# A change to a kernel

A Trainium2 kernel in raw Bass. Each change is traced through the code before it is run; then its result is given, and at the end why.

## The inputs

From the reference program:

~~~python
D_MODEL = 1024
BATCH = 1
SEQ = 256
DEPTH = 2
GRID_W = 64
MEM_LEN = 256
HEAD_DIM = 64
DA_HEADS = 4
DA_VDIM = 2 * HEAD_DIM
DA_QK = DA_HEADS * 2 * HEAD_DIM
DA_V = DA_HEADS * DA_VDIM
Q_BLOCK = 128
NA_HEADS = 8
NA_W = NA_HEADS * HEAD_DIM
NA_WIN_ROWS = 8
NA_WIN_COLS = 16
NA_QCOLS = 16
NA_KCOLS = 32
SC_W = 512
SC_K = 3
N_BRANCH = 3
BRANCH_W = 512
IN_SPLITS = (DA_QK, DA_QK, DA_V, NA_W, NA_W, NA_W, SC_W, SC_W, SC_W, N_BRANCH * D_MODEL)
IN_COLS = 7680
XA_HEADS = 4
XA_DIM = D_MODEL // XA_HEADS
D_FF = 2816
FFN_K = 3
ROPE_THETA = 10000.0
LN_EPS = 1e-5
D_MIX = D_MODEL
GLA_HEADS = 4
GLA_DK = 64
GLA_DV = 128
GLA_QK = GLA_HEADS * GLA_DK
GLA_WIDTH = GLA_HEADS * GLA_DV
GLA_LOWRANK = 16
GLA_TAU = 16.0
GLA_CHUNK = 64
SSD_HEADS = 8
SSD_HEADDIM = 64
SSD_WIDTH = SSD_HEADS * SSD_HEADDIM
SSD_GROUPS = 2
SSD_STATE = 64
SSD_BC = SSD_GROUPS * SSD_STATE
SSD_CONV = 4
SSD_CONV_DIM = SSD_WIDTH + 2 * SSD_BC
SSD_CHUNK = 128
D_FF_2 = 3584
N_EXPERTS = 8
TOP_K = 2
EPS = 1e-6
def setup_inputs(seed=0):
    out = dict(first_inputs(seed))
    for name, value in second_inputs(seed + 1).items():
        if name != "x":
            out[name + "_2"] = value
    return out
def setup_inputs(seed=0):
    import zlib
    import numpy as np
    out = dict(_drawn_inputs(seed))
    spreads = {}
    factors = {'lam_q1': 3.766,
     'lam_q2': 4.191,
     'lam_k2': 5.825,
     'subln_g': 8.0,
     'rpb': 8.0,
     'ffn_conv_b': 7.385,
     'norm1_w_2': 3.745,
     'gla_a_b_2': 5.076,
     'gla_norm_w_2': 8.0,
     'conv_b_2': 6.269,
     'ssd_norm_w_2': 26.762,
     'norm2_w_2': 3.473,
     'final_norm_w_2': 23.072,
     'd_skip_2': 30.057}
    for name, (base, spread) in spreads.items():
        noise = np.random.default_rng([zlib.crc32(name.encode()), seed]).standard_normal(out[name].shape)
        drawn = base * np.exp(spread * noise) if base else spread * noise
        out[name] = __import__('jax').numpy.asarray(drawn.astype(out[name].dtype))
    for name, factor in factors.items():
        out[name] = (out[name] * factor).astype(out[name].dtype)
    return out
~~~

## The kernel

This version passes the check below. Parts that the changes do not touch are left out, as marked.

~~~python
import math
from contextlib import ExitStack, contextmanager
import numpy as np
import concourse.bass as bass
from concourse import mybir
F32 = mybir.dt.float32
F32R = mybir.dt.float32r
ALU = mybir.AluOpType
ACT = mybir.ActivationFunctionType
AX = mybir.AxisListType
P = 128
TOK = 256
D = 1024
KD = D // P
DEPTH = 2
ALPHA = (2.0 * DEPTH) ** 0.25
SLOTS = 9
CH = 2048
CW = CH // KD
FF1, FF2 = 2816, 3584
EXPERTS = 8
# ... lines 22 to 30 left out
FIRST = {(kind, s): 2 * n for n, (kind, s) in enumerate(EXPERT_PARTS)}
NEG = -1.0e30
CHUNKS = 62
SLOT_OF = (4, 3, 1, 0)
# ... lines 35 to 37 left out
class Follow:
    def __init__(self, eng, own, given=()):
        self.eng, self.own, self.last = eng, own, own
        self.here, self.followed = {s.name: 1 for s in given}, set()
    def now(self, sem):
        return self.here.get(sem.name, 0)
    def bump(self, sem, by=1):
        self.followed.add(sem.name)
        self.here[sem.name] = self.here.get(sem.name, 0) + by
    def next(self, sem, by=1):
        self.bump(sem, by)
        return self.now(sem)
    def count(self, sem):
        self.last = sem if sem is not None else self.own
        self.bump(self.last)
        return self.last
# ... lines 54 to 105 left out
def program(nc, io):
    w_in, w_branch, w_mix, xa_q, xa_kv, xa_o, ffn_in, ffn_out = (
        io[n] for n in ("w_in", "w_branch", "w_mix_out", "xa_q", "xa_kv", "xa_o", "ffn_w_in", "ffn_w_out"))
    with ExitStack() as ctx:
        def sb(name, *shape, dt=F32):
            return ctx.enter_context(nc.sbuf_tensor(name, [P, *shape], dt))
        def in_scope(scope, name, *shape, dt=F32):
            return scope.enter_context(nc.sbuf_tensor(name, [P, *shape], dt))
        def sem(name):
            return ctx.enter_context(nc.semaphore(name))
        def tiles(ap, k):
            return ap.rearrange("p (k t) -> p k t", k=k)
        def spread(ap, k):
            return ap.rearrange("p (o t) -> p o t", o=1).broadcast_to([P, k, ap.shape[1]])
        with ExitStack() as twin:
# ... lines 121 to 126 stand in the diff
        bias = work[:, 0:3072].rearrange("p (h j c) -> p h j c", h=8, j=6)
        with ExitStack() as twin:
# ... lines 129 to 136 stand in the diff
        conva, silu, act = (flat[:, i * 1024:(i + 1) * 1024].rearrange("p (b j t) -> p b j t", b=2, j=2) for i in range(3))
        scores = sb("scores", 2, 512)
        probs = sb("probs", 2, 512)
        const = sb("const", C_ALL)
        ones = sb("ones", P)
        zeros = sb("zeros", 512, dt=mybir.dt.bfloat16)
        par = sb("par", A_ALL)
        par2 = [par[:, l * B_ALL:(l + 1) * B_ALL] for l in range(DEPTH)]
        std = sb("std", TOK)
        peak = sb("peak", 2, 2)
        total = sb("total", 2, 2)
        lam = sb("lam", 8)
        ffp = sb("ffp", 8)
        eln = sb("eln", 24)
# ... lines 151 to 159 left out
        picks = sb("picks", EXPERTS + 1, 4)
# ... lines 161 to 164 left out
        with ExitStack() as loads:
# ... lines 166 to 169 left out
            with ExitStack() as twin:
                _, qb_hi, qb_lo, _, hc_hi, hc_lo, qa_hi, qa_lo = (in_scope(twin, n, k, TOK, dt=F32R) for n, k in (
                    ("under_q", 12), ("qb_hi", 4), ("qb_lo", 4), ("under_v", 12), ("hc_hi", 4), ("hc_lo", 4), ("qa_hi", 4), ("qa_lo", 4)))
            with ExitStack() as twin:
                _, mem_hi, mem_lo = (in_scope(twin, n, k, TOK, dt=F32R) for n, k in (("under_mem", 32), ("mem_hi", KD), ("mem_lo", KD)))
            with ExitStack() as twin:
                _, out_hi, _, out_lo = (in_scope(twin, n, k, TOK, dt=F32R) for n, k in (
                    ("under_out", 44), ("out_hi", 4), ("between_out", 4), ("out_lo", 4)))
            with ExitStack() as mixer:
                qa, ka, qb, gb, gc, hc = (in_scope(mixer, n, 4, TOK) for n in ("qa", "ka", "qb", "gb", "gc", "hc"))
                va, vb = (in_scope(mixer, n, 2, 512) for n in ("va", "vb"))
                qhalf = [[in_scope(mixer, f"qhalf{a}{m}", 4, TOK) for m in range(2)] for a in range(2)]
                probsT = in_scope(mixer, "probsT", 2, 2, 2, TOK)
            with ExitStack() as ffns:
                w_hi = in_scope(ffns, "w_hi", DEPTH_HI, CH, dt=F32R)
# ... lines 185 to 191 stand in the diff
        def mixer_place(l, i):
            return DEPTH * CHUNKS + MIXER_CHUNKS * l + i, SLOT_OF[(i + 2) % 4], mixer_highs[l][i % 3], KD * (NARROW if i == 3 else CW)
        def out_side(t, low):
            return (out_hi, out_lo)[low][:, t - 4, :] if t >= 4 else xs[low][:, t, :]
# ... lines 196 to 202 left out
        banks = ctx.enter_context(nc.psum_tensor("bank", [P, 8, 512], F32))
        bank = [banks[:, b, :] for b in range(8)]
# ... lines 205 to 215 left out
        cumr, ecum = flat[:, 0:CH], flat[:, 5120:6144]
        zt = ka[:, 2:4, :]
        seg = flat[:, CH:2 * CH].rearrange("p (c h t) -> p c h t", c=2, h=8)
        xw = kb[:, 0:2, :].rearrange("p k t -> p (k t)")
# ... lines 220 to 224 left out
        xn = tiles(flat[:, 0:CH], 2)
        xn_pieces = flat[:, 0:CH].rearrange("p (j a h c) -> p j a h c", j=2, a=2, h=2)
# ... lines 227 to 235 stand in the diff
        w_loaded = [sem(f"w_loaded{s}") for s in range(6)]
        w_used = [sem(f"w_used{s}") for s in range(6)]
        bank_full = [sem(f"bank_full{b}") for b in range(8)]
        bank_free = [sem(f"bank_free{b}") for b in range(8)]
        tensor_step, vector_step, scalar_step, pool_step = (sem(n + "_step") for n in ("tensor", "vector", "scalar", "pool"))
# ... lines 241 to 264 left out
        gather_full, gather_hi, gather_free = sem("gather_full"), sem("gather_hi"), sem("gather_free")
# ... lines 266 to 273 left out
        back_full, back_free, result_full, result_free, part_taken, ye_ready, share_full = (sem(n) for n in (
            "back_full", "back_free", "result_full", "result_free", "part_taken", "ye_ready", "share_full"))
        pair_exp, pair_ready, route_in, chosen_ready, crowd_ready, select_ready = (sem(n) for n in (
            "pair_exp", "pair_ready", "route_in", "chosen_ready", "crowd_ready", "select_ready"))
        chunk_hi, chunk_lo, chunk_done, src_ready, src_hi, src_lo = (
            sem(n) for n in ("chunk_hi", "chunk_lo", "chunk_done", "src_ready", "src_hi", "src_lo"))
# ... lines 280 to 326 left out
        def _(sp):
# ... lines 328 to 400 left out
        def _(pool):
# ... lines 402 to 445 left out
        def _(pe):
            f = Follow(pe, tensor_step, free)
            spent = []
            def mm(out, lhsT, rhs, start, stop, done=None, **kw):
                ins = nc.tensor.matmul(out, lhsT, rhs, start=start, stop=stop, **kw)
                if done is not None:
                    ins.then_inc(f.count(done), 1)
                elif spent:
                    ins.then_inc(f.count(w_used[spent.pop()]), 1)
# ... lines 455 to 466 left out
            def three(b, i, x, k=KD, turned=False, order=None, before=None, mixer=False):
                count, at, high = mixer_place(l, i)[0:3] if mixer else (CHUNKS * l + i, SLOT_OF[i % 4], highs[i % 3])
# ... lines 469 to 493 left out
            def narrow(b):
                count, at, high, n = mixer_place(l, 3)
# ... lines 496 to 562 left out
            def ffn(which, n, cover=None, summed_pair=None):
# ... lines 564 to 571 left out
                def first():
                    i, hi, lo = halves(KD)
# ... lines 574 to 587 left out
                def up(p, step):
                    for o, full in ((0, gate_full[p]), (1, up_full[p])):
# ... lines 590 to 592 left out
                        i, hi, lo = halves(KD)
# ... lines 594 to 601 left out
                def down(p, step):
# ... lines 603 to 605 left out
                    i, hi, lo = halves(2)
# ... lines 607 to 788 left out
            for l in range(DEPTH):
# ... lines 790 to 921 left out
                def out_part(n, tops):
                    count, at, high, _ = mixer_place(l, 12 + n)
# ... lines 924 to 939 left out
                pe.wait_ge(src_lo, 8 * DEPTH + 2 * l + 1)
                for n in range(2):
                    out_part(n, (4, 5, 6, 7))
                pe.wait_ge(src_lo, 8 * DEPTH + 2 * l + 2)
# ... lines 944 to 955 left out
                else:
# ... lines 957 to 976 left out
                    mm(bank[0][:, 8:16], every, chosen[:, 0, :], False, True)
                    mm(bank[0][:, 16:24], every, chosen[:, 0, :], True, False)
# ... lines 979 to 993 stand in the diff
                    def widen(e, kind, step, b, fresh=False):
                        for i in range(2):
# ... lines 996 to 1005 stand in the diff
                        for j in range(ETILES):
                            ins = nc.tensor.transpose(both[:, j, :], eact[:, j * P:(j + 1) * P], ident)
                        ins.then_inc(f.count(turned), 1)
                    def down(e, step):
                        pe.wait_ge(eact_ready, f.next(eact_ready))
                        for i in range(2):
                            tops = range(2 * i, 2 * i + 2)
                            hi, lo = part(e, FIRST["down", step] + i, 2)
                            for t in tops:
                                for x, w, last in ((eact_hi, hi, False), (eact_hi, lo, False), (eact_lo, hi, True)):
                                    for n in range(2):
                                        end = (step, t) == (STEPS - 1, ETILES - 1) and last
                                        mm(bank[4 + n][:, :], x[:, t, :], w[:, t - 2 * i, n * 512:(n + 1) * 512],
                                           (step, t) == (0, 0) and w is hi and x is eact_hi, end,
                                           part_done if last and (t, n) == (tops[-1], 1) else None)
                    def result():
                        for n in range(2):
                            pe.wait_ge(part_taken, f.next(part_taken))
                        for q in (2, 3, 0, 1):
                            for j in range(2):
                                k = 2 * q + j
                                for y in (ye_hi, ye_lo):
                                    mm(bank[4 + q][:, j * TOK:(j + 1) * TOK], y[:, k * P:(k + 1) * P], back[:, :], y is ye_hi, y is ye_lo,
                                       result_full if j and y is ye_lo else None)
                    def results_taken(n):
                        pe.wait_ge(result_free, f.now(result_free) + n)
                    def experts():
                        pe.wait_ge(select_ready, f.next(select_ready))
                        for b in range(2, 8):
                            taken(b)
                        gather()
                        shares(0)
# ... lines 1038 to 1044 stand in the diff
                            for step in range(1, STEPS):
                                pe.wait_ge(gate_silu, f.next(gate_silu))
                                widen(e, "gate", step, 0)
# ... lines 1048 to 1050 left out
                                widen(e, "up", step, 2)
                                if e and step == 1:
                                    results_taken(4)
                                    f.bump(result_free, 4)
                                down(e, step - 1)
# ... lines 1056 to 1066 stand in the diff
                        pe.wait_ge(back_free, f.next(back_free))
                        result()
                        f.bump(result_free, 4)
# ... lines 1070 to 1083 left out
        def _(dve):
# ... lines 1085 to 1087 left out
            def pairs(b):
                return tiles(bank[b][:, :], 2)
            def take(b, dst, src=None):
                dve.wait_ge(bank_full[b], f.next(bank_full[b]))
                v.tensor_copy(dst, pairs(b) if src is None else src).then_inc(f.count(bank_free[b]), 1)
            def norm_centre(at=5):
                dve.wait_ge(mean_ready, f.next(mean_ready))
                for q in range(4):
                    y = yT[:, 2 * q:2 * q + 2, :]
                    v.tensor_tensor(y, y, spread(bank[at][:, 0:TOK], 2), ALU.subtract).then_inc(f.count(centred), 1)
            def low_part(l, i):
                n, at = (4 if 30 <= i < 42 else 8) * CW, SLOT_OF[i % 4]
                dve.wait_ge(chunk_hi, CHUNKS * l + i + 1)
                v.tensor_tensor(ring_low[:, at, 0:n], ring(at)[:, 0:n], highs[i % 3][:, 0:n].bitcast(F32), ALU.subtract).then_inc(chunk_lo, 1)
            def mixer_low(l, i):
                count, at, high, n = mixer_place(l, i)
                dve.wait_ge(chunk_hi, count + 1)
                dve.wait_ge(chunk_lo, count)
                v.tensor_tensor(ring_low[:, at, 0:n], ring(at)[:, 0:n], high[:, 0:n].bitcast(F32), ALU.subtract).then_inc(chunk_lo, 1)
            def normed(src, gains, biases=None, halves=(x_hi, x_lo), covered=None):
                hi, lo = halves
# ... lines 1109 to 1116 left out
                for q in range(4 if biases is not None else 0):
                    dve.wait_ge(x_hi_ready, f.next(x_hi_ready))
                    for k in (2 * q, 2 * q + 1):
                        v.scalar_tensor_tensor(lo[:, k, :], yT[:, k, :], biases[:, k:k + 1], hi[:, k, :].bitcast(F32),
                                               ALU.add, ALU.subtract).then_inc(f.count(x_lo_ready if k % 2 else vector_step), 1)
# ... lines 1122 to 1139 left out
            def lows(gains, biases, out_of, halves):
                hi, lo = halves
                for q in range(4):
# ... lines 1143 to 1151 left out
                    part = slice(2 * q, 2 * q + 2)
                    v.tensor_tensor(lo[:, part, :], xT[:, part, :], hi[:, part, :].bitcast(F32), ALU.subtract).then_inc(f.count(x_lo_ready), 1)
# ... lines 1154 to 1168 left out
            def peaks(u, scale, add=None):
# ... lines 1170 to 1172 left out
                if add is None:
                    v.tensor_scalar(s, pairs(b), -scale, None, ALU.mult).then_inc(f.count(bank_free[b]), 1)
                else:
                    v.scalar_tensor_tensor(s, pairs(b), -scale, add, ALU.mult, ALU.subtract).then_inc(f.count(bank_free[b]), 1)
# ... lines 1177 to 1193 left out
            def split_low(which, i, n, order=None):
                dve.wait_ge(ffn_hi, ffn_base[which] + (i if order is None else order) + 1)
                if i == 3 * n - 1:
                    dve.wait_ge(ffn_done, ffn_base[which] + i + 2 - DEPTH_HI)
                v.tensor_tensor(ffn_low(i, n), ring(ffn_slot(i, n)), w_hi[:, i % DEPTH_HI, :].bitcast(F32), ALU.subtract).then_inc(ffn_lo, 1)
            def dense(which, form, n, first, folds):
# ... lines 1200 to 1202 left out
                def finish(p, i):
                    dve.wait_ge(up_full[p], f.next(up_full[p]))
                    dve.wait_ge(silu_ready[p], f.next(silu_ready[p]))
                    v.tensor_tensor(act[:, p, :, :], silu[:, p, :, :], pairs(2 * p + 1), ALU.mult).then_inc(f.count(product_ready[p]), 1)
                    dve.wait_ge(act_hi_ready[p], f.next(act_hi_ready[p]))
                    v.tensor_tensor(act_lo[:, p, :, :], act[:, p, :, :], act_hi[:, p, :, :].bitcast(F32), ALU.subtract).then_inc(f.count(act_ready[p]), 1)
# ... lines 1209 to 1216 left out
            for l in range(DEPTH):
                with f.trip(LAYERS[l]):
                    def mix_lambda():
# ... lines 1220 to 1226 left out
                        v.scalar_tensor_tensor(lam[:, 4:5], lam[:, 3:4], lam[:, 2:3], par[:, A_LAM0:A_LAM0 + 1],
                                               ALU.subtract, ALU.subtract).then_inc(f.count(vector_step), 1)
# ... lines 1229 to 1373 left out
                    for h in range(4):
                        b, part = 2 + h % 2, slice(2 * h, 2 * h + 2)
# ... lines 1376 to 1445 left out
            for l in range(DEPTH):
# ... lines 1447 to 1497 left out
                v.scalar_tensor_tensor(zt, zt, 0.0, tiles(scores[:, 0, :], 2), ALU.min, ALU.subtract).then_inc(f.count(decay_out), 1)
# ... lines 1499 to 1505 left out
                v.scalar_tensor_tensor(wtail, cumt[:, 16:24], float(D), cumt[:, 0:8], ALU.mult, ALU.subtract).then_inc(f.count(vector_step), 1)
                for q in range(4):
                    if q == 2:
# ... lines 1509 to 1511 left out
                        v.tensor_tensor(scores[:, 1, :].rearrange("p (n c) -> p n c", c=64), run[:, :, 63:64].broadcast_to([P, 8, 64]), run,
                                        ALU.subtract).then_inc(f.count(cum_ready), 1)
# ... lines 1514 to 1520 left out
                    for i in range(4):
                        c, h = q // 2, 4 * (q % 2) + i
                        v.scalar_tensor_tensor(seg[:, c, h, :], cum[:, i * P:(i + 1) * P], cumt[:, 8 * c + h:8 * c + h + 1],
                                               const[:, C_BAN:C_BAN + P], ALU.subtract, ALU.add).then_inc(
# ... lines 1525 to 1535 left out
                for t in range(2):
                    dve.wait_ge(bank_full[2 + t], f.next(bank_full[2 + t]))
                    v.tensor_tensor(tiles(vb[:, t, :], 8), tiles(bank[2 + t][:, :], 8),
                                    dt[:, 8 * t:8 * t + 8].rearrange("p (h o) -> p h o", o=1).broadcast_to([P, 8, 64]), ALU.mult).then_inc(f.count(bank_free[2 + t]), 1)
                take(1, btok, bank[1][:, 0:P])
                dve.wait_ge(bank_full[0], f.next(bank_full[0]))
                for m in range(2):
                    v.tensor_scalar(ktok[m], pairs(0), half[m], None, ALU.mult).then_inc(f.count(bank_free[0] if m else vector_step), 1)
                mixer_low(l, 9)
                allow = const[:, C_DIAG:C_DIAG + P].bitcast(mybir.dt.uint32)
                for a in range(2):
                    dve.wait_ge(bank_full[2 + a], f.next(bank_full[2 + a]))
                    v.copy_predicated(att[:, a, :, :], spread(allow, 4), tiles(bank[2 + a][:, :], 4)).then_inc(f.count(bank_free[2 + a]), 1)
# ... lines 1549 to 1552 left out
                for c in range(2):
                    for g in range(2):
                        s = seg[:, c, 4 * g:4 * g + 4, :]
                        v.tensor_tensor(s, s, spread(bank[1][:, (2 * c + g) * P:(2 * c + g + 1) * P], 4), ALU.mult).then_inc(f.count(bank_free[1] if (c, g) == (1, 1) else vector_step), 1)
# ... lines 1557 to 1561 left out
                for j in range(2):
                    dve.wait_ge(bank_full[4 + j], f.next(bank_full[4 + j]))
                    for n in range(3):
# ... lines 1565 to 1570 left out
                        ins.then_inc(f.count(bank_free[4 + j] if n == 2 else vector_step), 1)
# ... lines 1572 to 1578 left out
                for j in range(2):
                    dve.wait_ge(bank_full[2 + j], f.next(bank_full[2 + j]))
                    for i in range(2):
                        t = 2 * j + i
                        v.scalar_tensor_tensor(merged[:, 4 + t, :], qb[:, t, :], p2[:, B_DS + t:B_DS + t + 1], pairs(2 + j)[:, i, :],
                                               ALU.mult, ALU.add).then_inc(f.count(bank_free[2 + j] if i else vector_step), 1)
# ... lines 1585 to 1593 left out
                for j in range(2):
                    dve.wait_ge(bank_full[4 + j], f.next(bank_full[4 + j]))
                    v.scalar_tensor_tensor(merged[:, 2 * j:2 * j + 2, :], merged[:, 2 * j:2 * j + 2, :], p2[:, B_GN:B_GN + 1], pairs(4 + j),
                                           ALU.mult, ALU.mult).then_inc(f.count(bank_free[4 + j]), 1)
# ... lines 1598 to 1603 left out
                def out_low(t):
                    dve.wait_ge(src_hi, 12 * DEPTH + 2 * l + (1 if t else 2))
                    hi, lo = (out_hi, out_lo) if t else (xs[0][:, 0:4, :], xs[1][:, 0:4, :])
                    v.tensor_tensor(lo[:, :, :], merged[:, t:t + 4, :], hi[:, :, :].bitcast(F32), ALU.subtract).then_inc(src_lo, 1)
                for j in range(2):
                    dve.wait_ge(gates_in, f.next(gates_in))
                    m = merged[:, 2 * j:2 * j + 2, :]
                    v.tensor_tensor(m, m, gb[:, 2 * j:2 * j + 2, :], ALU.mult).then_inc(f.count(merged_ready if j else bank_free[3]), 1)
# ... lines 1612 to 1626 left out
                else:
# ... lines 1628 to 1635 left out
                    v.tensor_tensor(pair[:, 0:2], b2[:, :, 1], b2[:, :, 0], ALU.subtract).then_inc(f.count(route_in), 1)
                    dve.wait_ge(f.last, f.now(f.last))
                    v.tensor_copy(placef, place[:, :]).then_inc(f.count(vector_step), 1)
                    v.memset(picks[:, EXPERTS:EXPERTS + 1, :], 0.0).then_inc(f.count(vector_step), 1)
# ... lines 1640 to 1643 left out
                    for t in range(2):
                        v.tensor_scalar(chosen[:, t, :], number, placef[:, 8 * t:8 * t + 1], None, ALU.is_equal).then_inc(f.count(vector_step), 1)
                    dve.wait_ge(f.last, f.now(f.last))
                    for t in range(2):
                        v.scalar_tensor_tensor(chosen[:, t, :], number, placef[:, 8 * t + 1:8 * t + 2], chosen[:, t, :],
                                               ALU.is_equal, ALU.add).then_inc(f.count(chosen_ready if t else vector_step), 1)
# ... lines 1650 to 1655 left out
                    dve.wait_ge(f.last, f.now(f.last))
                    for t in range(2):
                        v.tensor_scalar(route[:, t, :], number, placef[:, 8 * t:8 * t + 1], pair[:, 2 + t:3 + t], ALU.is_equal, ALU.mult).then_inc(f.count(vector_step), 1)
# ... lines 1659 to 1664 stand in the diff
                    v.tensor_reduce(crowd[:, 0:1], bank[0][:, 16:24], AX.X, ALU.max).then_inc(f.count(bank_free[0]), 1)
                    dve.wait_ge(f.last, f.now(f.last))
                    v.tensor_scalar(crowded[:, :], crowd[:, 0:1], float(P), None, ALU.is_gt).then_inc(f.count(crowd_ready), 1)
                    def low(e, c):
                        h = (e * len(PARTS) + c) % DEPTH_HI
                        dve.wait_ge(part_hi, f.next(part_hi))
                        v.tensor_tensor(ew_lo[:, h, :], ring(c % 6), ew_hi[:, h, :].bitcast(F32),
                                        ALU.subtract).then_inc(w_used[c % 6], 1)
                    def form(c):
                        dve.wait_ge(part_done, c)
                        dve.wait_ge(gate_silu, f.next(gate_silu))
                        v.scalar_tensor_tensor(eact, esilu, share, bank[2], ALU.mult, ALU.mult).then_inc(f.count(turn_ready), 1)
                    def finish():
# ... lines 1678 to 1692 stand in the diff
                            at = slice(n * 512, (n + 1) * 512)
                            v.tensor_tensor(ye_lo[:, at], bank[4 + n], ye_hi[:, at].bitcast(F32), ALU.subtract).then_inc(part_taken, 1)
                    def results(banks_of):
                        dve.wait_ge(result_free, f.now(result_free))
                        for q in banks_of:
# ... lines 1698 to 1708 stand in the diff
                            for c, (kind, step, i) in enumerate(PARTS):
                                for s in range(STEPS):
                                    if c == FIRST["up", s] + 5:
                                        form(base + FIRST["up", s] + 2)
                                if e or c >= ahead:
                                    low(e, c)
# ... lines 1715 to 1719 left out
                                    results((2, 3))
                                if e and c == FIRST["up", 0] + 6:
                                    results((0, 1))
# ... lines 1723 to 1731 stand in the diff
                    def last_norm():
                        dve.wait_ge(std_ready, f.next(std_ready))
# ... lines 1734 to 1738 left out
                        f.bump(vector_step, 4)
                    experts(2)
                    last_norm()
                    with dve.If(dve.value_load(crowded[0:1, 0:1], min_val=0, max_val=1) > 0):
                        v.tensor_scalar(picks[:, :, 0:2], picks[:, :, 0:2], -float(P), None, ALU.add).then_inc(f.count(vector_step), 1)
# ... lines 1744 to 1755 left out
        def _(eng):
            f = Follow(eng, scalar_step, free)
            a = nc.scalar
            def take(b, dst, src=None):
                eng.wait_ge(bank_full[b], f.next(bank_full[b]))
                a.copy(dst, tiles(bank[b][:, :], 2) if src is None else src).then_inc(f.count(bank_free[b]), 1)
            def split_high(which, i, n):
# ... lines 1763 to 1766 left out
                a.copy(w_hi[:, i % DEPTH_HI, :], ring(s)).then_inc(ffn_hi, 1)
            loads = [0] * 6
            def high_part(l, i):
# ... lines 1770 to 1776 left out
                a.copy(highs[i % 3][:, 0:n], ring(at)[:, 0:n]).then_inc(chunk_hi, 1)
            def mixer_high(l, i):
                count, at, high, n = mixer_place(l, i)
# ... lines 1780 to 1787 left out
                a.copy(high[:, 0:n], ring(at)[:, 0:n]).then_inc(chunk_hi, 1)
# ... lines 1789 to 1837 left out
            def dense(which, silu_of, n, first, folds):
# ... lines 1839 to 1842 left out
                def finish(p, i):
# ... lines 1844 to 1847 left out
                    a.copy(act_hi[:, p, :, :], act[:, p, :, :]).then_inc(f.count(act_hi_ready[p]), 1)
# ... lines 1849 to 1872 left out
            for l in range(DEPTH):
                with f.trip(LAYERS[l]):
# ... lines 1875 to 1882 left out
                    for u in range(18):
                        if u < 16:
                            exps(u)
                        for k in fills(u):
                            b, i, c = 6 + k % 2, k % 2, 6 + k
                            if k < 2:
                                eng.wait_ge(bank_full[b], f.next(bank_full[b]))
                                for m in range(2):
                                    a.activation(qhalf[1][m][:, 2 * i:2 * i + 2, :], tiles(bank[b][:, :], 2), ACT.Copy,
                                                 scale=half[m]).then_inc(f.count(bank_free[b] if m else scalar_step), 1)
# ... lines 1893 to 1921 left out
                    def mix_high(n):
                        part = slice(2 * n, 2 * n + 2)
# ... lines 1924 to 1961 left out
                    def out_high(h):
                        b = 2 + h % 2
                        eng.wait_ge(bank_full[b], f.now(bank_full[b]) + LAYERS[l][f"bank_full{b}"] - 2 + h // 2)
                        a.copy(xs[0][:, 2 * h:2 * h + 2, :], tiles(bank[b][:, :], 2)).then_inc(src_hi, 1)
# ... lines 1966 to 2000 left out
            for l in range(DEPTH):
# ... lines 2002 to 2006 left out
                def conv_first(c):
# ... lines 2008 to 2011 left out
                    for i in range(2):
# ... lines 2013 to 2015 left out
                        ins.then_inc(conv_raw if i else bank_free[c], 1)
# ... lines 2017 to 2046 left out
                a.activation(flat[:, CH:2 * CH], flat[:, CH:2 * CH], ACT.Exp).then_inc(f.count(scalar_step), 1)
# ... lines 2048 to 2052 left out
                for j in range(2):
                    eng.wait_ge(bank_full[j], f.next(bank_full[j]))
                    a.copy(merged[:, 2 * j:2 * j + 2, :], tiles(bank[j][:, :], 2))
                    a.activation(osq[:, 2 * j:2 * j + 2, :], tiles(bank[j][:, :], 2), ACT.Square).then_inc(bank_free[j], 1)
# ... lines 2057 to 2069 left out
                a.activation(std[:, 4:12], bank[4][:, 0:8], ACT.Sqrt, bias=eps2, scale=1.0 * D // P).then_inc(f.count(normed_std), 1)
# ... lines 2071 to 2074 left out
                a.copy(out_hi[:, :, :], merged[:, 4:8, :]).then_inc(src_hi, 1)
# ... lines 2076 to 2080 left out
                a.copy(xs[0][:, 0:4, :], merged[:, 0:4, :]).then_inc(src_hi, 1)
# ... lines 2082 to 2088 left out
                else:
                    def high(e, c, done):
                        if done > 0:
                            eng.wait_ge(part_done, done)
                        eng.wait_ge(ffn_loaded[c % 6], f.next(ffn_loaded[c % 6], 16))
                        a.copy(ew_hi[:, (e * len(PARTS) + c) % DEPTH_HI, :], ring(c % 6)).then_inc(f.count(part_hi), 1)
                    biased(yT, mods[:, l, 24:32], x_pieces, x_pieces)
                    high(0, 0, 0)
                    high(0, 1, 0)
# ... lines 2098 to 2112 stand in the diff
                    def outputs():
                        for n in range(2):
# ... lines 2115 to 2123 stand in the diff
                            base = f.now(part_done)
                            for c, (kind, step, i) in enumerate(PARTS):
                                if e or c >= ahead:
                                    high(e, c, base + c + 1 - DEPTH_HI)
                                if e and c == DEPTH_HI - 1:
                                    outputs()
                                for s in range(STEPS):
                                    if c == FIRST["gate", s] + 5:
                                        if s:
                                            finish()
                                        form()
# ... lines 2135 to 2143 stand in the diff
                        eng.wait_ge(part_done, f.now(part_done))
                        outputs()
                    def last_norm(turns):
                        for n, q in enumerate((2, 3, 0, 1)):
                            eng.wait_ge(result_free, 4 * EXPERTS * (turns + 1) - 2 + n)
# ... lines 2149 to 2246 left out
~~~

## The check

Each version is built for the chip and then run in the instruction-level simulator with its race detector on. The run must end, and the outputs must be finite and agree with the reference within bounds. A version can fail by a data race, a semaphore race, a deadlock, NaN or inf, wrong values, a read of memory that it has not written, or a refusal by the build. The simulator fills memory that was never written with NaN and refuses most reads of bytes that still belong to an earlier tile.

## Change 1, to the kernel above

~~~diff
--- before.py
+++ after.py
@@ -121,6 +121,8 @@
             ring_low = in_scope(twin, "ring_low", 6, CH, dt=F32R)
         ring_head = sb("ring_head", 6, CH)
         xT = sb("xT", KD, TOK)
+        with ExitStack() as twin:
+            _, rows_hi = (in_scope(twin, n, 2, D, dt=F32R) for n in ("under_rows", "rows_hi"))
         work = sb("work", 2 * CH)
         yT = tiles(work[:, 0:CH], KD)
         merged = tiles(work[:, CH:2 * CH], KD)
@@ -129,8 +131,11 @@
             ye_lo, ye_hi = (in_scope(twin, n, D, dt=F32R) for n in ("ye_lo", "ye_hi"))
         memT = sb("memT", KD, TOK)
         with ExitStack() as twin:
-            _, back = (in_scope(twin, n, k * TOK, dt=F32R) for n, k in (("under_back", 2), ("back", 1)))
+            select = in_scope(twin, "select", 2, TOK, dt=F32R)
+            back = in_scope(twin, "back", TOK, dt=F32R)
         kb = sb("kb", 4, TOK)
+        with ExitStack() as twin:
+            _, gathered_hi, gathered_lo = (in_scope(twin, n, KD, TOK, dt=F32R) for n in ("under_gathered", "gathered_hi", "gathered_lo"))
         gates = sb("gates", 24, TOK)
         flat = gates[:, :, :].rearrange("p n t -> p (n t)")
         squares = tiles(flat[:, 0:CH], KD)
@@ -185,7 +190,7 @@
                 x_hi, x_lo = (in_scope(ffns, n, KD, TOK, dt=F32R) for n in ("x_hi", "x_lo"))
                 act_hi, act_lo = (in_scope(ffns, n, 2, 2, TOK, dt=F32R) for n in ("act_hi", "act_lo"))
         ew_hi, ew_lo = (sb(n, DEPTH_HI, CH, dt=F32R) for n in ("ew_hi", "ew_lo"))
-        xe_hi, xe_lo = (sb(n, KD, P, dt=F32R) for n in ("xe_hi", "xe_lo"))
+        rows_lo = sb("rows_lo", 2, D, dt=F32R)
         eact_hi, eact_lo = (sb(n, ETILES, P, dt=F32R) for n in ("eact_hi", "eact_lo"))
         highs = [chunk_high[:, :], ring_low[:, 5, :], ring_low[:, 2, :]]
         mixer_highs = [[highs[0], highs[1], highs[2]], [highs[0], highs[2], highs[1]]]
@@ -227,9 +232,9 @@
         mix_banks, xa_banks, ffn_banks = (((4, 5), (6, 7)), (4, 6, 5, 7)), (((4, 5), (6, 7)), (2, 3, 4, 5)), (((0, 1), (3, 4)), (5, 6, 7, 4))
         def feature(k, out_of):
             return bank[out_of[k // 2]][:, (k % 2) * TOK:(k % 2 + 1) * TOK]
-        htok = work[:, CH:2 * CH].rearrange("p (t d) -> p t d", t=2)
         share = small[:, 57:58]
-        select, weigh = (tiles(kb[:, i, :], 2) for i in range(2))
+        weigh = tiles(kb[:, 3, :], 2)
+        gather_order = [(0, 0, 2), (1, 0, 3), (0, 1, 7), (1, 1, 2), (0, 2, 3), (1, 2, 7), (0, 3, 2), (1, 3, 3)]
         esilu, eact = flat[:, 0:EC], flat[:, 1024:1024 + EC]
         both = tiles(bank[6], ETILES)
         slots = const[:, C_IOTA:C_IOTA + P]
@@ -979,15 +984,21 @@
                     mm(bank[0][:, 16:24], every, chosen[:, 1, :], False, True, bank_full[0])
                     idle_products(4, 1)
                     def gather():
-                        for q in range(2):
-                            for i in range(4):
+                        his, los = f.now(gather_hi), f.now(gather_free)
+                        for n, (low, q, b) in enumerate(gather_order):
+                            if n in (3, 5, 7):
+                                pe.wait_ge(gather_hi, his + (n - 1) // 2)
+                            elif n in (4, 6):
+                                pe.wait_ge(gather_free, los + (n - 2) // 2)
+                            for i in range(2):
                                 for t in range(2):
-                                    k = 4 * q + i
-                                    mm(bank[2 + q][:, i * P:(i + 1) * P], htok[:, t, k * P:(k + 1) * P], select[:, t, :],
-                                       t == 0, t == 1, gather_full if (i, t) == (3, 1) else None)
+                                    k = 2 * q + i
+                                    mm(bank[b][:, i * TOK:(i + 1) * TOK], (rows_hi, rows_lo)[low][:, t, k * P:(k + 1) * P], select[:, t, :],
+                                       t == 0, t == 1, gather_full if (i, t) == (1, 1) else None)
                     def shares(e):
                         for t in range(2):
-                            mm(bank[1][:, 0:1], select[:, t, :], picks[:, e, 2 + t:3 + t], t == 0, t == 1, share_full if t else None)
+                            chosen_by = select[:, t, (e % 2) * P:(e % 2 + 1) * P].bitcast(F32)
+                            mm(bank[1][:, 0:1], chosen_by, picks[:, e, 2 + t:3 + t], t == 0, t == 1, share_full if t else None)
                     def part(e, c, k):
                         pe.wait_ge(w_used[c % 6], f.next(w_used[c % 6]))
                         return [tiles(t[:, (e * len(PARTS) + c) % DEPTH_HI, :], k) for t in (ew_hi, ew_lo)]
@@ -996,10 +1007,12 @@
                             hi, lo = part(e, FIRST[kind, step] + i, WK)
                             for k in range(WK):
                                 t = WK * i + k
-                                if fresh and t % 4 == 0:
+                                if fresh and t % 2 == 0:
+                                    pe.wait_ge(gather_hi, f.next(gather_hi))
                                     pe.wait_ge(gather_free, f.next(gather_free))
-                                for x, w, last in ((xe_hi, hi, False), (xe_hi, lo, False), (xe_lo, hi, True)):
-                                    mm(bank[b][:, :], x[:, t, :], w[:, k, :], t == 0 and w is hi and x is xe_hi, t == KD - 1 and last,
+                                mine = slice((e % 2) * P, (e % 2 + 1) * P)
+                                for x, w, last in ((gathered_hi, hi, False), (gathered_hi, lo, False), (gathered_lo, hi, True)):
+                                    mm(bank[b][:, :], x[:, t, mine], w[:, k, :], t == 0 and w is hi and x is gathered_hi, t == KD - 1 and last,
                                        part_done if last and k == WK - 1 else None)
                     def turn():
                         pe.wait_ge(turn_ready, f.next(turn_ready))
@@ -1038,7 +1051,7 @@
                         for e in range(EXPERTS):
                             if e:
                                 pe.wait_ge(back_free, f.next(back_free))
-                            widen(e, "gate", 0, 0, True)
+                            widen(e, "gate", 0, 0, e % 2 == 0)
                             widen(e, "up", 0, 2)
                             if e:
                                 result()
@@ -1056,11 +1069,11 @@
                             pe.wait_ge(gate_silu, f.next(gate_silu))
                             turn()
                             pe.wait_ge(select_ready, f.next(select_ready))
-                            if e < EXPERTS - 1:
-                                gather()
                             for t in range(2):
                                 ins = nc.tensor.transpose(bank[0][:, t * P:(t + 1) * P], weigh[:, t, :], ident)
                             ins.then_inc(f.count(back_full), 1)
+                            if e % 2 and e < EXPERTS - 1:
+                                gather()
                             if e < EXPERTS - 1:
                                 shares(e + 1)
                             down(e, STEPS - 1)
@@ -1659,6 +1672,12 @@
                         v.tensor_scalar(second[:, t, :], number, placef[:, 8 * t + 1:8 * t + 2], pair[:, 4 + t:5 + t], ALU.is_equal, ALU.mult).then_inc(f.count(vector_step), 1)
                     dve.wait_ge(f.last, f.now(f.last))
                     v.tensor_tensor(picks[:, 0:EXPERTS, 2:4].rearrange("p e t -> p t e"), route[:, :, :], second[:, :, :], ALU.add).then_inc(f.count(vector_step), 1)
+                    for q in range(4):
+                        part = slice(512 * (q % 2), 512 * (q % 2) + 512)
+                        f.bump(bank_full[4 + q])
+                        dve.wait_ge(src_hi, 14 * DEPTH + q + 1)
+                        v.tensor_tensor(rows_lo[:, q // 2, part], bank[4 + q], rows_hi[:, q // 2, part].bitcast(F32),
+                                        ALU.subtract).then_inc(f.count(bank_free[4 + q]), 1)
                     dve.wait_ge(bank_full[0], f.next(bank_full[0]))
                     v.tensor_tensor(picks[:, 0:EXPERTS, 0:2].rearrange("p e t -> p t e"), tiles(bank[0][:, 0:16], 2), chosen[:, :, :],
                                     ALU.mult).then_inc(f.count(vector_step), 1)
@@ -1678,15 +1697,20 @@
                         dve.wait_ge(eact_hi_ready, f.next(eact_hi_ready))
                         v.tensor_tensor(eact_lo[:, :, :], both, eact_hi[:, :, :].bitcast(F32), ALU.subtract).then_inc(f.count(eact_ready), 1)
                     def gathered(q):
-                        dve.wait_ge(gather_hi, f.next(gather_hi))
-                        ks = slice(4 * q, 4 * q + 4)
-                        v.tensor_tensor(xe_lo[:, ks, :], tiles(bank[2 + q][:, :], 4), xe_hi[:, ks, :].bitcast(F32),
-                                        ALU.subtract).then_inc(f.count(gather_free), 1)
+                        dve.wait_ge(gather_full, f.next(gather_full, 2))
+                        v.tensor_copy(gathered_lo[:, 2 * q:2 * q + 2, :], pairs((3, 2, 7, 3)[q])).then_inc(f.count(gather_free), 1)
+                    def chosen_pair(e):
+                        for t in range(2):
+                            for a in range(2):
+                                v.tensor_scalar(select[:, t, a * P:(a + 1) * P], slots, picks[:, e + a, t:t + 1], None,
+                                                ALU.is_equal).then_inc(f.count(select_ready if t and a else vector_step), 1)
                     def selections(e):
+                        more = e % 2 and e < EXPERTS - 1
                         for t in range(2):
-                            v.tensor_scalar(weigh[:, t, :], slots, picks[:, e, t:t + 1], None, ALU.is_equal).then_inc(f.count(vector_step), 1)
-                        for t in range(2):
-                            v.tensor_scalar(select[:, t, :], slots, picks[:, e + 1, t:t + 1], None, ALU.is_equal).then_inc(f.count(select_ready if t else vector_step), 1)
+                            v.tensor_scalar(weigh[:, t, :], slots, picks[:, e, t:t + 1], None,
+                                            ALU.is_equal).then_inc(f.count(select_ready if t and not more else vector_step), 1)
+                        if more:
+                            chosen_pair(e + 1)
                     def answers_low():
                         for n in range(2):
                             dve.wait_ge(ye_ready, f.next(ye_ready))
@@ -1698,11 +1722,10 @@
                             dve.wait_ge(result_full, f.next(result_full))
                             add_gated(l, 1, q, 4 + q, result_free)
                     def experts(ahead):
-                        for t in range(2):
-                            v.tensor_scalar(select[:, t, :], slots, picks[:, 0, t:t + 1], None, ALU.is_equal).then_inc(f.count(select_ready if t else vector_step), 1)
-                        for q in range(2):
-                            if ahead:
-                                low(0, q)
+                        chosen_pair(0)
+                        for q in range(4):
+                            if ahead and q % 2 == 0:
+                                low(0, q // 2)
                             gathered(q)
                         for e in range(EXPERTS):
                             base = f.now(part_done)
@@ -1723,9 +1746,9 @@
                                 if c == FIRST["gate", 2]:
                                     selections(e)
                             finish()
-                            if e < EXPERTS - 1:
-                                gathered(0)
-                                gathered(1)
+                            if e % 2 and e < EXPERTS - 1:
+                                for q in range(4):
+                                    gathered(q)
                             f.bump(part_done, len(PARTS))
                         answers_low()
                         results((2, 3, 0, 1))
@@ -2098,15 +2121,16 @@
                     eng.wait_ge(route_in, f.next(route_in))
                     a.activation(pair[:, 0:2], pair[:, 0:2], ACT.Exp).then_inc(f.count(pair_exp), 1)
                     for q in range(4):
-                        take(4 + q, htok[:, q // 2, 512 * (q % 2):512 * (q % 2) + 512], bank[4 + q][:, :])
+                        eng.wait_ge(bank_full[4 + q], f.next(bank_full[4 + q]))
+                        a.copy(rows_hi[:, q // 2, 512 * (q % 2):512 * (q % 2) + 512], bank[4 + q][:, :]).then_inc(src_hi, 1)
                     def form():
                         a.activation(esilu, bank[0], ACT.Silu).then_inc(f.count(gate_silu), 1)
                     def finish():
                         eng.wait_ge(turned, f.next(turned))
                         a.copy(eact_hi[:, :, :], both).then_inc(f.count(eact_hi_ready), 1)
                     def gathered(q):
-                        eng.wait_ge(gather_full, f.next(gather_full))
-                        a.copy(xe_hi[:, 4 * q:4 * q + 4, :], tiles(bank[2 + q][:, :], 4)).then_inc(f.count(gather_hi), 1)
+                        eng.wait_ge(gather_full, f.next(gather_full, 2) - 1)
+                        a.copy(gathered_hi[:, 2 * q:2 * q + 2, :], tiles(bank[(2, 7, 3, 2)[q]], 2)).then_inc(f.count(gather_hi), 1)
                     def shared():
                         eng.wait_ge(share_full, f.next(share_full))
                         a.copy(share, bank[1][:, 0:1])
@@ -2115,9 +2139,9 @@
                             a.copy(ye_hi[:, n * 512:(n + 1) * 512], bank[4 + n]).then_inc(ye_ready, 1)
                     def experts(ahead):
                         a.preload_act_table(ACT.Silu)
-                        for q in range(2):
-                            if ahead:
-                                high(0, 2 + q, 0)
+                        for q in range(4):
+                            if ahead and q % 2 == 0:
+                                high(0, 2 + q // 2, 0)
                             gathered(q)
                         shared()
                         for e in range(EXPERTS):
@@ -2135,9 +2159,10 @@
                             finish()
                             eng.wait_ge(back_full, f.next(back_full))
                             a.copy(back[:, :], bank[0][:, 0:TOK]).then_inc(f.count(back_free), 1)
+                            if e % 2 and e < EXPERTS - 1:
+                                for q in range(4):
+                                    gathered(q)
                             if e < EXPERTS - 1:
-                                gathered(0)
-                                gathered(1)
                                 shared()
                             f.bump(part_done, len(PARTS))
                         a.preload_act_table(ACT.Sqrt)
~~~

### Trace

1. The hunks, in order.
- `rows_hi` [2, D] F32R is a second name placed after `under_rows` in a twin scope, over the bytes of `work` (`under_rows` covers `xT`, 2048 floats; `rows_hi` covers `work` 0:2048, which is `yT`).
- `under_back` becomes `select` [2, TOK] F32R, over the first 512 floats that follow; `back` keeps its place at 512:768.
- `gathered_hi`, `gathered_lo` [KD, TOK] F32R after `under_gathered`, over `gates`.
- `xe_hi`, `xe_lo` (2 x 1024 floats) become `rows_lo` (2048 floats).
- `htok` goes; `weigh` moves to `kb[:, 3, :]`; `gather_order` is new.
- PE: `gather`, `shares`, `widen`, `experts` work in pairs of experts.
- Vector: `rows_lo` split, `gathered`, `chosen_pair`, `selections`, `experts`. Scalar: `rows_hi` copy, `gathered`, `experts`.

2. Which bytes does `rows_hi` name? The twin opens after `xT` is allocated and before `work`. A scope that closes gives its bytes back, so the twin starts where `work` will start, unlike the comparison of an "under" tensor with what precedes. `under_rows` is 2 x 1024 = 2048 floats = work[0:2048] = `yT`; `rows_hi` is work[2048:4096] = `merged`, the bytes of the old `htok` (`work[:, CH:2*CH]`). This corrects step 1: `rows_hi` lies over `merged`, not `yT`. The old copy wrote the same bytes at the same point, so `merged` is free there.

3. The same reading for `select`: the twin stands after `memT` and before `kb`. `kb` is 4 x 256 = 1024 floats; `select` is kb[0:512] (rows 0, 1), `back` is kb[512:768] (row 2), as before. `weigh` is row 3. Old `select` and `weigh` were rows 0 and 1. No overlap among the three. Is row 3 in use by others then? `xw` uses rows 0:2; `kb` is a mixer tensor, dead in the expert phase as far as printed. The line for other users of row 3 is left out.

4. `gathered_hi` and `gathered_lo`: the twin stands before `gates`, 24 x 256 = 6144 floats. `under_gathered` = flat[0:2048], `gathered_hi` = flat[2048:4096], `gathered_lo` = flat[4096:6144]. `esilu` is flat[0:EC], `eact` flat[1024:1024+EC]; ETILES*P = 512 = EC, so both stay under 2048. `xn` is flat[0:2048]. `seg` flat[2048:4096] and `ecum` 5120:6144 are mixer uses, finished earlier in the layer. Nothing overlaps in the expert phase as printed.

5. Space: `xe` pair is 2 x 8 x 128 x 4 = 8192 bytes; `rows_lo` is 2 x 1024 x 4 = 8192. No growth.

6. Scalar row copy: `rows_hi` written with `eng.wait_ge(bank_full[4+q], ...)`, then `src_hi` += 1. Vector waits `src_hi >= 14*DEPTH + q + 1`. Earlier increments of `src_hi`: `out_high(h)` in the first loop increments per h. Its waits give h//2 and part 2h:2h+2 of `xs[0]`, so h runs 0..3, 4 per layer. The second loop adds two per layer, and `out_low` waits `12*DEPTH + 2*l + 1 or 2`. So before the second loop it is 12*DEPTH, and after two layers 12*2 + 4 = 28 = 14*DEPTH. The wait 14*DEPTH + q + 1 = 29..32 then matches the four copies. Who else waits `src_hi`? The out_low waits are met by 28. Consistent.

7. Vector then subtracts `bank[4+q]` minus `rows_hi`, and frees `bank_free[4+q]` itself; `f.bump(bank_full[4+q])` keeps its count. Does scalar still bump `bank_free`? Its old `take` counted it; now vector counts once per bank, so PE's total is unchanged. Scalar's read precedes vector's by `src_hi`. Vector's operand pair: one PSUM, one SBUF, legal. PE's `idle_products(4, 1)` follows the row transposes; its bank choice is in omitted lines, the same before and after. Scalar and vector both read bank 4+q, ordered; scalar reading bank 5 while vector reads 4 are different banks.

8. PE `gather` reads `rows_hi`, `rows_lo`. Order at the start: `select_ready` wait, `taken(2..7)`, which wait for `bank_free` 4..7, hence `rows_lo` and, through it, `rows_hi`. Bank 2, 3, 7 taken too. `select` is F32R with F32R rows: dtypes agree. 0/1 selects are exact in F32R, written by `tensor_scalar` into F32R tiles. `shares` reads `select` as F32 by bitcast with F32 `picks`: agree.

9. The gather's 8 groups: n0 hi q0 b2; n1 lo q0 b3; n2 hi q1 b7; n3 lo q1 b2; n4 hi q2 b3; n5 lo q2 b7; n6 hi q3 b2; n7 lo q3 b3.
- n3 (b2) needs hi(q0) read: `gather_hi >= his+1`. Good.
- n4 (b3) needs lo(q0) read: `gather_free >= los+1`. Good.
- n5 (b7) needs hi(q1): `his+2`. Good.
- n6 (b2) needs lo(q1): `los+2`. Good.
- n7 (b3) needs hi(q2): `his+3`. Good.
Scalar banks (2,7,3,2) and vector (3,2,7,3) match. Scalar waits full 1,3,5,7; vector 2,4,6,8. f.next(gather_full, 2) - 1 is right. Each group is one 512-float bank, two halves with `start` t == 0: the second half's start clears bits on the whole bank, but the first half is complete. Fine.

10. Do low matmuls give `gathered_lo` correct precision? Low rows in F32R, copied to F32R. `gathered_hi` is a selection of already rounded values: exact.

11. `widen` fresh on even e: t even waits `gather_hi` and `gather_free` by next, four trips, total 4 each per pair. `his` at gather is f.now, with all previous counts consumed: start 0, then 4, 8, 12. Match.

12. Reuse across pairs: at odd e, gather runs after the transposes, after `select_ready`. Scalar `gathered` overwrites `gathered_hi` when `gather_full` arrives, after PE issued all widens of e (in-order completion of MATMULs), so safe. Vector likewise. Bank state at that point: bank 2 holds "up" of the last step, read by `form`; PE's `turn` waited `turn_ready`, which comes after `form`. Bank 3: is it in use? `widen(e,"up",step,2)` uses 2 and gate uses 0; 3 is free. Bank 7 carries `result` q=3 of expert e-1 (banks 4+q): with e odd, `results((0,1))` and (2,3) must be read; q=3 is read before `results_taken(4)` waited at step 1. Closed. Bank 7 next receives result of e: `result()` for e is issued in expert e+1 after `widen`, in which the fresh waits `gather_hi` 4 and `gather_free` 4 passed, so bank 7 reads are complete.

13. Bank 2's next write: `widen(e+1,"up",0,2)` follows fresh waits: closed. Bank 0: back transposes are written after `turn`; gate of e+1 waits `back_free`. Now gather precedes nothing there.

14. `selections(e)` on vector, at c == FIRST["gate",2] of e. Writes `weigh` (row 3): its last reader is the PE transposes of e-1, whose completion vector must know. Vector has waited for part_done values of e at `form`, later than those transposes. Good. For odd e, `chosen_pair(e+1)` overwrites all `select`; readers: gather for the pair, earlier, and `shares(e)`, issued at the end of e-1 before `down(e-1)`. Vector waits `part_done` of expert e before: PE order makes shares complete. Closed. `shares(e+1)` for even e reads the odd half of the existing `select`: e+1 odd, slice 128:256, right. For e odd, `shares(e+1)` follows the `select_ready` wait. Right.

15. `select_ready` counts: PE waits once at start and once per e. `chosen_pair(0)` counts at (t,a)=(1,1): one. Even e: `weigh` t=1 counts one. Odd e<7: only chosen_pair counts one; the `weigh` writes precede on the same engine, and completion is in order on the strict FIFO. e=7: `more` False, one. Total matches.

16. Semaphore `f.now(f.last)` uses on vector: `picks` read by `chosen_pair(0)` sits after the `crowded` ops. As before, those reads follow an earlier wait: `dve.wait_ge(f.last...)` before `crowded`, covering `picks` 0:2 written prior to it? f.last then is bank_free[0], counted by the reduce after the picks write, so it covers them. Before the inserted loop, the `second`/`route` add counts vector_step without reading by it. The loop reads neither. Closed.

17. Scalar and vector deadlock: at odd e scalar `finish`, back copy, then `gathered(0..3)`; PE issues transposes before gather, so `back_full` comes first. Vector `finish` needs `eact_hi_ready`, then `gathered`. PE `down(e, STEPS-1)` comes after gather, needing n3 etc.; scalar is past back copy by then. But scalar's `high` for part done: PE down's parts were split earlier within the PARTS loop. No cycle. At the start: vector's `low(0,0)`, `gathered(0)`, `low(0,1)`, `gathered(1)`; scalar's `high(0,2)`, `gathered(0)`, `gathered(1)`, `high(0,3)`: highs 0,1 exist earlier. Vector `low(0,1)` waits part_hi 2, met. For the second turn, `experts(0)` skips them.

18. In the second turn (crowd), `gather()` at the start writes banks 2, 3, 7 after `taken(b)` in range 2..8 and PE's `select_ready`. Bank 7 there holds last results until freed; the crowd-turn `taken` uses counts of `bank_free`, while the results use `result_free`. In the first turn PE ends with `result()` then `f.bump(result_free, 4)`. The second gather writes bank 7 (n=2), which holds q=3 results awaiting `add_gated`. Previously gather used banks 2 and 3 only. Is it ordered? Vector executes `results((2,3,0,1))` in program order, then last_norm, then `picks` change, then `chosen_pair(0)`, whose `select_ready` PE waits. That is the order, so the bank is read by then; the old count at `select_ready` per turn is one plus one per expert in both.

19. `rows_hi` persists over the crowd turn; does anything write `merged` in between? `last_norm` uses `yT`/`squares`; omitted parts are the same bytes as `htok` previously needed.
`gathered_*` over flat[2048:6144], though, must survive only within a pair, but may be written by an omitted reader: `add_gated` and `last_norm` scratch. `squares` is flat[0:2048], as is `xn`. Printed lines put nothing there.

20. Weighing: every semaphore count matched, every bank reuse has its wait, the overlays avoid one another. The riskiest access is bank 7 in `gather`, closed by `results_taken(4)` in the loop and by `select_ready` at the crowd turn. Users of `kb` row 3 and the upper `gates` in omitted lines remain the residual risk. The forecast is a pass.

Verdict before the run: it passes the check (chance of passing: 77 in 100).

### Result

The version passed the check. It also gave the right result on a Trainium2 chip.

## Why change 1 passed

A near version deadlocked:

~~~text
DeadlockException: Deadlock detected!
simulate(): machine quiescent with 58 timeline(s) still parked — deadlock:
  core 0 I-17442: parked on SemWait { wait: SyncWait { sync_type: semaphore, id: 210, ant_name: Some("gather_hi"), wait_mode: sem_ge_imm, wait_value: Some(5), wait_reg: None }, receive_overhead_ns: 29 }
  core 0 I-1746
~~~

From that version to this one:

~~~diff
--- before.py
+++ after.py
@@ -1070,9 +1070,9 @@
                             turn()
                             pe.wait_ge(select_ready, f.next(select_ready))
-                            if e % 2 and e < EXPERTS - 1:
-                                gather()
                             for t in range(2):
                                 ins = nc.tensor.transpose(bank[0][:, t * P:(t + 1) * P], weigh[:, t, :], ident)
                             ins.then_inc(f.count(back_full), 1)
+                            if e % 2 and e < EXPERTS - 1:
+                                gather()
                             if e < EXPERTS - 1:
                                 shares(e + 1)
~~~

The easiest place to break is the order in the PE stream at an odd expert. `gather()` is no longer self-contained: at n = 3 it runs `pe.wait_ge(gather_hi, his + (n - 1) // 2)`, because bank 2 must be read out before it is rewritten. That `gather_hi` comes from the scalar engine's `gathered(0)`, which stands after `eng.wait_ge(back_full, f.next(back_full))` and the copy to `back`. Only PE's transposes raise `back_full`.

Here the transposes and `ins.then_inc(f.count(back_full), 1)` precede `gather()`, so the scalar engine can pass the back copy and reach `gathered(0)`.

The near version called `gather()` before the transposes. After the first gather, the e = 0 `widen` advances PE's count to 4, so at e = 1 `his` is 4 and the n = 3 wait is for 5, the value in the message. PE waits for the scalar engine, which by its printed order cannot reach `gathered(0)` before `back_full`; the excerpt does not show that second wait. The rule comes from the code: an engine must not wait in mid-stream for another that still waits for its own later instruction.

The old `gather()` had no waits inside, so standing before the transposes did no harm there.

The trace in hindsight. The forecast was right. Step 17 decided it: "PE issues transposes before gather, so `back_full` comes first". Step 9's waits and step 11's `his` of 0, 4, 8, 12 fit the message's 5.

False: step 1, "`rows_hi` covers `work` 0:2048, which is `yT`"; it covers 2048:4096, `merged`, as step 2 corrects. The same bracket's "`under_rows` covers `xT`" is false too: it covers `work` 0:2048, `yT`. Step 17, "`low(0,0)`, `gathered(0)`, `low(0,1)`, `gathered(1)`"; with `q % 2 == 0` the vector order is `low(0,0)`, `gathered(0)`, `gathered(1)`, `low(0,1)`, which still does not block.

Steps 3, 4, 7, 14 and 19 lean on left-out lines: other users of `kb` row 3 and of the gates, `idle_products`, the order of `PARTS`. The pass settles those for the inputs run. Whether the crowd turn ran is not shown.

To carry over. When a block of matmuls gains waits on another engine's readout, check that everything this other engine does before that readout needs only PE instructions already issued ahead of the wait.
